# Earlier loading of the gate, bias and residual rows around the last projection groups, with the matching Vector-engine work rearranged

A Trainium2 kernel in raw Bass, reviewed for correctness before it was run.

## The reference

~~~python
import jax, jax.numpy as jnp
from jax import lax
import numpy as np
D_MODEL = 1024
BATCH = 1
SEQ = 128
DEPTH = 1
DEC_BATCH = 1
DEC_SEQ = 512
PAST_LEN = 128
GRID_W = 64
D_RNN = D_MODEL
RNN_HEADS = 16
RNN_BLOCK = D_RNN // RNN_HEADS
RG_CONV_W = 4
RG_C = 8.0
D_CONV = D_MODEL
CONV_K = 31
N_EXPERTS = 16
EC_CAPACITY = 2
D_FF_E = 2 * D_MODEL
D_IN = D_RNN + 2 * D_CONV + 2 * D_MODEL
EPS = 1e-6
kernel_name = 'hybrid_rglru_conformer_ecmoe_diffusion_step'
def rmsnorm(x, g):
    xf = x.astype(jnp.float32)
    y = xf * lax.rsqrt(jnp.mean(xf * xf, axis=-1, keepdims=True) + EPS)
    return (y * g.astype(jnp.float32)).astype(x.dtype)
def layernorm(x, g, b):
    xf = x.astype(jnp.float32)
    mu = jnp.mean(xf, axis=-1, keepdims=True)
    var = jnp.mean(jnp.square(xf - mu), axis=-1, keepdims=True)
    y = (xf - mu) * lax.rsqrt(var + EPS)
    return (y * g.astype(jnp.float32) + b.astype(jnp.float32)).astype(x.dtype)
def dwconv_seq(u, w, b, pad_l, pad_r):
    C = u.shape[-1]
    y = lax.conv_general_dilated(u, w[:, None, :].astype(u.dtype), window_strides=(1,),
                                 padding=[(pad_l, pad_r)],
                                 dimension_numbers=('NWC', 'WIO', 'NWC'),
                                 feature_group_count=C)
    return y + b.astype(u.dtype)
def dwconv_grid_vertical(u, w, b):
    B, L, C = u.shape
    rows = L // GRID_W
    ug = u.reshape(B, rows, GRID_W, C)
    y = lax.conv_general_dilated(ug, w[:, None, None, :].astype(u.dtype), window_strides=(1, 1),
                                 padding=[(CONV_K // 2, CONV_K // 2), (0, 0)],
                                 dimension_numbers=('NHWC', 'HWIO', 'NHWC'),
                                 feature_group_count=C)
    return y.reshape(B, L, C) + b.astype(u.dtype)
def _lru_combine(left, right):
    a1, b1 = left
    a2, b2 = right
    return a1 * a2, a2 * b1 + b2
def rglru_direction(xc, gate_w, gate_b, lam, h0, reverse):
    B, L, R = xc.shape
    xh = xc.reshape(B, L, RNN_HEADS, RNN_BLOCK)
    gates = jnp.einsum('blhi,ghij->gblhj', xh, gate_w.astype(jnp.float32)).reshape(2, B, L, R)
    gates = gates + gate_b.astype(jnp.float32)[:, None, None, :]
    r = jax.nn.sigmoid(gates[0])
    i = jax.nn.sigmoid(gates[1])
    log_a = -RG_C * r * jax.nn.softplus(-lam.astype(jnp.float32))
    a = jnp.exp(log_a)
    bterm = jnp.sqrt(-jnp.expm1(2.0 * log_a)) * (i * xc)
    a_cum, h_zero = lax.associative_scan(_lru_combine, (a, bterm), reverse=reverse, axis=1)
    h = a_cum * h0[:, None, :] + h_zero
    h_last = h[:, 0] if reverse else h[:, -1]
    return h, h_last
def rglru_branch(xr, h0_f, h0_b, conv_w, conv_b, gate_w, gate_b, lam):
    pad_l = RG_CONV_W // 2
    xc = dwconv_seq(xr, conv_w, conv_b, pad_l, RG_CONV_W - 1 - pad_l).astype(jnp.float32)
    h_f, last_f = rglru_direction(xc, gate_w[0], gate_b[0], lam[0], h0_f.astype(jnp.float32), False)
    h_b, last_b = rglru_direction(xc, gate_w[1], gate_b[1], lam[1], h0_b.astype(jnp.float32), True)
    return (h_f + h_b).astype(xr.dtype), last_f, last_b
def conformer_branch(xv, xg, grid, dw_w, dw_b, ln_g, ln_b):
    u = xv * jax.nn.sigmoid(xg)
    if grid:
        u = dwconv_grid_vertical(u, dw_w, dw_b)
    else:
        u = dwconv_seq(u, dw_w, dw_b, CONV_K // 2, CONV_K // 2)
    return jax.nn.silu(layernorm(u, ln_g, ln_b))
def ec_moe(v, w_router, w_e1, w_e3, w_e2):
    B, n, D = v.shape
    cap = EC_CAPACITY * n // N_EXPERTS
    affin = jax.nn.softmax((v @ w_router).astype(jnp.float32), axis=-1)
    g, idx = lax.top_k(jnp.swapaxes(affin, 1, 2), cap)
    xe = jax.vmap(lambda xb, ib: xb[ib])(v, idx)
    hdn = jax.nn.silu(jnp.einsum('becd,edf->becf', xe, w_e1)) * jnp.einsum('becd,edf->becf', xe, w_e3)
    ye = jnp.einsum('becf,efd->becd', hdn, w_e2) * g[..., None].astype(v.dtype)
    out = jax.vmap(lambda ib, yb: jnp.zeros((n, D), yb.dtype).at[ib.reshape(-1)].add(yb.reshape(-1, D)))(idx, ye)
    return out
def trunk_layer(x, mod, h0_f, h0_b, grid, norm1_g, norm2_g, w_in, rnn_conv_w, rnn_conv_b,
                rnn_gate_w, rnn_gate_b, rnn_lambda, w_rnn_out, conv_dw_w, conv_dw_b,
                conv_ln_g, conv_ln_b, w_conv_out, w_out, w_router, w_e1, w_e3, w_e2):
    sh1, sc1, g1, sh2, sc2, g2 = jnp.split(mod[:, None, :].astype(x.dtype), 6, axis=-1)
    u = rmsnorm(x, norm1_g) * (1 + sc1) + sh1
    z = u @ w_in
    xr, xv, xg, ga, gb = jnp.split(z, [D_RNN, D_RNN + D_CONV, D_RNN + 2 * D_CONV,
                                      D_RNN + 2 * D_CONV + D_MODEL], axis=-1)
    y_a, last_f, last_b = rglru_branch(xr, h0_f, h0_b, rnn_conv_w, rnn_conv_b,
                                       rnn_gate_w, rnn_gate_b, rnn_lambda)
    y_b = conformer_branch(xv, xg, grid, conv_dw_w, conv_dw_b, conv_ln_g, conv_ln_b)
    merged = jax.nn.sigmoid(ga) * (y_a @ w_rnn_out) + jax.nn.sigmoid(gb) * (y_b @ w_conv_out)
    x = x + g1 * (merged @ w_out)
    v = rmsnorm(x, norm2_g) * (1 + sc2) + sh2
    x = x + g2 * ec_moe(v, w_router, w_e1, w_e3, w_e2)
    return x, last_f, last_b
def setup_inputs(seed: int = 0) -> dict:
    key = jax.random.key(seed)
    ks = jax.random.split(key, 32)
    f32 = jnp.float32
    nrm = lambda k, shape, s: jax.random.normal(k, shape, f32) * s
    u = jax.random.uniform(ks[12], (DEPTH, 2, D_RNN), f32, minval=0.9, maxval=0.999)
    a0 = u ** (1.0 / RG_C)
    lam = jnp.log(a0) - jnp.log1p(-a0)
    return {
        'x_prompt': nrm(ks[0], (BATCH, SEQ, D_MODEL), 1.0),
        'x_sample': nrm(ks[1], (DEC_BATCH, DEC_SEQ, D_MODEL), 1.0),
        'state_rglru': nrm(ks[2], (DEC_BATCH, DEPTH, 2, D_RNN), 0.5),
        'c': nrm(ks[3], (DEC_BATCH, D_MODEL), 1.0),
        'c_ctx': nrm(ks[4], (D_MODEL,), 1.0),
        'norm1_g': 1.0 + nrm(ks[5], (DEPTH, D_MODEL), 0.02),
        'norm2_g': 1.0 + nrm(ks[6], (DEPTH, D_MODEL), 0.02),
        'w_mod': nrm(ks[7], (DEPTH, D_MODEL, 6 * D_MODEL), 0.5 * D_MODEL ** -0.5),
        'b_mod': nrm(ks[8], (DEPTH, 6 * D_MODEL), 0.01),
        'w_in': nrm(ks[9], (DEPTH, D_MODEL, D_IN), D_MODEL ** -0.5),
        'rnn_conv_w': nrm(ks[10], (DEPTH, RG_CONV_W, D_RNN), RG_CONV_W ** -0.5),
        'rnn_conv_b': nrm(ks[11], (DEPTH, D_RNN), 0.01),
        'rnn_gate_w': nrm(ks[13], (DEPTH, 2, 2, RNN_HEADS, RNN_BLOCK, RNN_BLOCK), RNN_BLOCK ** -0.5),
        'rnn_gate_b': nrm(ks[14], (DEPTH, 2, 2, D_RNN), 0.01),
        'rnn_lambda': lam,
        'w_rnn_out': nrm(ks[15], (DEPTH, D_RNN, D_MODEL), D_RNN ** -0.5),
        'conv_dw_w': nrm(ks[16], (DEPTH, CONV_K, D_CONV), CONV_K ** -0.5),
        'conv_dw_b': nrm(ks[17], (DEPTH, D_CONV), 0.01),
        'conv_ln_g': 1.0 + nrm(ks[18], (DEPTH, D_CONV), 0.02),
        'conv_ln_b': nrm(ks[19], (DEPTH, D_CONV), 0.01),
        'w_conv_out': nrm(ks[20], (DEPTH, D_CONV, D_MODEL), D_CONV ** -0.5),
        'w_out': nrm(ks[21], (DEPTH, D_MODEL, D_MODEL), D_MODEL ** -0.5),
        'w_router': nrm(ks[22], (DEPTH, D_MODEL, N_EXPERTS), D_MODEL ** -0.5),
        'w_e1': nrm(ks[23], (DEPTH, N_EXPERTS, D_MODEL, D_FF_E), D_MODEL ** -0.5),
        'w_e3': nrm(ks[24], (DEPTH, N_EXPERTS, D_MODEL, D_FF_E), D_MODEL ** -0.5),
        'w_e2': nrm(ks[25], (DEPTH, N_EXPERTS, D_FF_E, D_MODEL), D_FF_E ** -0.5),
        'final_norm_g': 1.0 + nrm(ks[26], (D_MODEL,), 0.02),
    }
def reference(x_prompt, x_sample, state_rglru, c, c_ctx, norm1_g, norm2_g, w_mod, b_mod, w_in,
              rnn_conv_w, rnn_conv_b, rnn_gate_w, rnn_gate_b, rnn_lambda, w_rnn_out,
              conv_dw_w, conv_dw_b, conv_ln_g, conv_ln_b, w_conv_out, w_out, w_router,
              w_e1, w_e3, w_e2, final_norm_g):
    x = x_prompt
    bp = x.shape[0]
    zeros_h = jnp.zeros((bp, D_RNN), jnp.float32)
    ctx_states = []
    for l in range(DEPTH):
        lp = (norm1_g[l], norm2_g[l], w_in[l], rnn_conv_w[l], rnn_conv_b[l], rnn_gate_w[l],
              rnn_gate_b[l], rnn_lambda[l], w_rnn_out[l], conv_dw_w[l], conv_dw_b[l],
              conv_ln_g[l], conv_ln_b[l], w_conv_out[l], w_out[l], w_router[l],
              w_e1[l], w_e3[l], w_e2[l])
        mod_ctx = jax.nn.silu(c_ctx)[None, :] @ w_mod[l] + b_mod[l]
        x, last_f, last_b = trunk_layer(x, mod_ctx, zeros_h, zeros_h, False, *lp)
        ctx_states.append(jnp.stack([last_f, last_b], axis=1).astype(x_prompt.dtype))
    y_prompt = rmsnorm(x, final_norm_g)
    new_state_rglru = jnp.stack(ctx_states, axis=1)
    x = x_sample
    for l in range(DEPTH):
        lp = (norm1_g[l], norm2_g[l], w_in[l], rnn_conv_w[l], rnn_conv_b[l], rnn_gate_w[l],
              rnn_gate_b[l], rnn_lambda[l], w_rnn_out[l], conv_dw_w[l], conv_dw_b[l],
              conv_ln_g[l], conv_ln_b[l], w_conv_out[l], w_out[l], w_router[l],
              w_e1[l], w_e3[l], w_e2[l])
        mod = jax.nn.silu(c) @ w_mod[l] + b_mod[l]
        x, _, _ = trunk_layer(x, mod, state_rglru[:, l, 0], state_rglru[:, l, 1], True, *lp)
    y_sample = rmsnorm(x, final_norm_g)
    return (y_prompt, y_sample, new_state_rglru)
_drawn_inputs = setup_inputs
def setup_inputs(seed=0):
    import zlib
    import numpy as np
    out = dict(_drawn_inputs(seed))
    spreads = {}
    factors = {'norm1_g': 5.482,
     'norm2_g': 8.0,
     'rnn_gate_b': 8.0,
     'conv_dw_b': 8.0,
     'conv_ln_g': 8.0,
     'conv_ln_b': 8.0,
     'final_norm_g': 2.781}
    for name, (base, spread) in spreads.items():
        noise = np.random.default_rng([zlib.crc32(name.encode()), seed]).standard_normal(out[name].shape)
        drawn = base * np.exp(spread * noise) if base else spread * noise
        out[name] = __import__('jax').numpy.asarray(drawn.astype(out[name].dtype))
    for name, factor in factors.items():
        out[name] = (out[name] * factor).astype(out[name].dtype)
    return out
~~~

## The kernel before

This version passed the check below.

Parts that the change does not touch are left out, as marked.

~~~python
from contextlib import ExitStack
import concourse.bass as bass
from concourse import mybir
P = 128
D = 1024
KD = D // P
NP, NS = 128, 512
N = NP + NS
NT = N // P
HALF = N // 2
GRID_W = 64
GRID_H = NS // GRID_W
TAPS4 = 4
TAPS31 = 31
MID = TAPS31 // 2
E = 16
FF = 2 * D
KF = FF // P
CAP_P = 2 * NP // E
CAP_S = 2 * NS // E
CAP = CAP_S + CAP_P
DIN = 5 * D
EPS = 1e-6
RG_C = 8.0
S0 = NP + 3
LX = 644
LXP = LX + TAPS4
ALU = mybir.AluOpType
ACT = mybir.ActivationFunctionType
AX = mybir.AxisListType
# ... lines 31 to 34 left out
G_STATE, G_RCB, G_CDB, G_RCW, G_GB, G_LAM, G_CDW, G_NLAM = 0, 2, 3, 4, 8, 12, 14, 45
NG = 47
NCOLS = C_TAB + 8 * NG
SLOT = 4096
NSLOT = 6
WA_OFF = 0
TEMPS = 2 * SLOT
GATE_BANKS = (4, 0, 6, 2)
MOE_SLOTS = [0, 1, 2, 3, 4, 5]
# ... lines 44 to 70 left out
def trunk_layer(nc, a):
# ... lines 72 to 84 left out
    mod_rows = nc.dram_tensor("mod_rows", [4, 6 * D], F32, kind="Internal").ap()
    xn_dram = nc.dram_tensor("xn_dram", [N, D], F32, kind="Internal").ap()
    acc_dram = nc.dram_tensor("acc_dram", [N, D], F32, kind="Internal").ap()
    with ExitStack() as ctx:
        place = {}
        def sb(name, shape, dt=F32):
            place[name] = -(-nc.sbuf_base // 32) * 32
            return ctx.enter_context(nc.sbuf_tensor(name, shape, dt))
        def rounded(name, under, at, *shape):
            return nc.alloc_sbuf_tensor_at(name, [P, *shape], F32R, offset=place[under] + 4 * at)
        def sem(name):
            return ctx.enter_context(nc.semaphore(name))
# ... lines 97 to 133 left out
        ps = ctx.enter_context(nc.psum_tensor("ps", [P, 8, 512], F32))
        turned_merged = ps[:, 5:7, :].rearrange("p b c -> p (b c)")[:, 0:N]
        def flat(t):
            return t[:, :, :].rearrange("p a b -> p (a b)")
        ya_f, cu_f = flat(ya), flat(cu)
        def slot(s, n=1):
            return ring[:, s * SLOT:(s + n) * SLOT]
# ... lines 141 to 155 left out
        at = 16 * LX
        glu = temps(at, 2, N)
        cv = temps(at + 2 * N, 2, N)
        xc = temps(at + 4 * N, 2, LX)
        ln_mu = gw[:, :, :, :].rearrange("p a b c -> p (a b c)")[:, 0:N]
        ln_rs = ring[:, 2 * SLOT:2 * SLOT + N]
        at = 2 * SLOT + D
        merged = ring[:, at:at + NT * D].rearrange("p (t d) -> p t d", t=NT)
        vT = ring[:, at:at + N * KD].rearrange("p (k c) -> p k c", k=KD)
        gate_rows2 = [ring[:, at + NT * D + 512 * t:at + NT * D + 512 * (t + 1)] for t in range(NT)]
        m_hi = rounded("m_hi", "ring", at + NT * D, KD, N)
        y_hi = rounded("y_hi", "ring", at + 2 * NT * D, KD, N)
        u_hi = rounded("u_hi", "xr", 0, KD, N)
        u_lo = rounded("u_lo", "uT", 0, KD, N)
        m_lo = rounded("m_lo", "uT", 0, KD, N)
        a_lo = rounded("a_lo", "ring", WA_OFF, 3, KD, 256)
        a_hi = [rounded(f"a_hi{n}", "ring", c, KD, 256) for n, c in enumerate((6 * D, 22 * D))]
        ya_lo = rounded("ya_lo", "ya", 0, KD, N)
        yb_lo = rounded("yb_lo", "cu", 0, KD, N)
        xn2 = ring[:, at + 2 * NT * D:at + 3 * NT * D].rearrange("p (t d) -> p t d", t=NT)
        b_raw = ring[:, 2 * D:6 * D].rearrange("p (n k c) -> p n k c", n=4, k=2)
        b_lo = rounded("b_lo", "ring", 2 * D, 4, 2, 512)
        b_hi = [rounded(f"b_hi{n}", "ring", c, 2, 512) for n, c in enumerate((0, D, 6 * D, 7 * D))]
        gate_rows = [flat(sg)[:, 0:512], flat(sg)[:, 512:1024], flat(xpad)[:, 0:512], flat(xpad)[:, 512:1024], flat(vecs)]
        xn1 = cu_f.rearrange("p (t d) -> p t d", t=NT)
        mod_row = ya_f[0:4, 0:2 * D]
        mod_lo = rounded("mod_lo", "ring", 0, 4, 2, 2 * D)
        mod_hi = rounded("mod_hi", "ring", 4 * SLOT, 2, 2, 2 * D)
        g1b = cu_f[:, 0:2 * D].rearrange("p (s d) -> p s d", s=2)
        bias1 = cu_f[:, 2 * D:3 * D]
        bias2 = cu_f[:, 3 * D:4 * D]
        g1b_lo = ya_f[:, D:3 * D].rearrange("p (s d) -> p s d", s=2)
        g2b_lo = ya_f[0:CAP, 3 * D:4 * D]
        prod = cu_f[:, 4 * D:5 * D].rearrange("p (b c) -> p b c", b=2)
        g2b = ya_f[0:CAP, 0:D]
        xe = ya_f[0:CAP, D:2 * D]
        ye = ya_f[0:CAP, 2 * D:3 * D]
        xeT = ya_f[:, 3 * D:3 * D + KD * CAP].rearrange("p (k c) -> p k c", k=KD)
        xe_hi = rounded("xe_hi", "ya", 3 * D + KD * CAP, KD, CAP)
        xe_lo = rounded("xe_lo", "ya", 3 * D, KD, CAP)
        h_hi = rounded("h_hi", "cu", 3 * D, KF, CAP)
        h_lo = rounded("h_lo", "sg", 0, KF, CAP)
        w_hi = [rounded("w_hi0", "uT", 0, 4, D), rounded("w_hi1", "xr", 0, 4, D)]
        ring_lo = rounded("ring_lo", "ring", 0, NSLOT, 4, D)
        hs = cu_f[0:CAP, 0:FF]
        gf = cu_f[:, 2 * D:3 * D]
        vec_loaded = sem("vec_loaded")
        x_loaded = sem("x_loaded")
        wr_loaded = sem("wr_loaded")
        consts_ready = sem("consts_ready")
        cols_turned = sem("cols_turned")
        cols_ready = sem("cols_ready")
        c_loaded = sem("c_loaded")
        c_turned = sem("c_turned")
        silu_ready = sem("silu_ready")
        silu_split = sem("silu_split")
        exp_lam_ready = sem("exp_lam_ready")
        decay_ready = sem("decay_ready")
        mod_loaded = [sem(f"mod_loaded{s}") for s in range(8)]
        mod_hi_ready = sem("mod_hi_ready")
        mod_split = sem("mod_split")
        mod_used = sem("mod_used")
        mod_row_ready = sem("mod_row_ready")
        mod_row_stored = sem("mod_row_stored")
        mod_tiled = sem("mod_tiled")
        mod_turned = sem("mod_turned")
# ... lines 222 to 251 left out
        lru_done = sem("lru_done")
        last_turned = sem("last_turned")
        last_ready = sem("last_ready")
        state_stored = sem("state_stored")
        ln_summed = sem("ln_summed")
        ln_centred = sem("ln_centred")
        ln_squared = sem("ln_squared")
        ln_sq_used = sem("ln_sq_used")
        ln_var = sem("ln_var")
        ln_root = sem("ln_root")
        ln_scaled = sem("ln_scaled")
        a_hi_ready = sem("a_hi_ready")
        a_split = sem("a_split")
        x_reloaded = sem("x_reloaded")
        piece_loaded = [sem(f"piece_loaded{n}") for n in range(4)]
        piece_hi = sem("piece_hi")
        piece_split = sem("piece_split")
        piece_used = sem("piece_used")
        tile_done = sem("tile_done")
        gate_ready = sem("gate_ready")
        m_ready = sem("m_ready")
        y_hi_ready = sem("y_hi_ready")
        y_split = sem("y_split")
        u_hi_ready = sem("u_hi_ready")
        u_split = sem("u_split")
        yb_hi_ready = sem("yb_hi_ready")
        yb_split = sem("yb_split")
        mt_turned = sem("mt_turned")
        mt_hi_ready = sem("mt_hi_ready")
        mt_split = sem("mt_split")
        rows_loaded = sem("rows_loaded")
        rows_ready = sem("rows_ready")
        x2_ready = sem("x2_ready")
        ssq2_ready = sem("ssq2_ready")
        ms2_ready = sem("ms2_ready")
        root2_ready = sem("root2_ready")
        r2_ready = sem("r2_ready")
        xn2_ready = sem("xn2_ready")
        rows_stored = sem("rows_stored")
        vt_turned = sem("vt_turned")
        vt_dve = sem("vt_dve")
        vt_act = sem("vt_act")
        logit_done = sem("logit_done")
        lg_ready = sem("lg_ready")
        lg_turned = sem("lg_turned")
        max_ready = sem("max_ready")
        exp_ready = sem("exp_ready")
        soft_ready = sem("soft_ready")
        soft_turned = sem("soft_turned")
        top_ready = sem("top_ready")
        top_turned = sem("top_turned")
        idx_ready = sem("idx_ready")
        w_loaded = [sem(f"w_loaded{s}") for s in range(NSLOT)]
        unit_hi = sem("unit_hi")
        unit_split = sem("unit_split")
        unit_used = sem("unit_used")
        xe_modulated = sem("xe_modulated")
        xe_hi_ready = sem("xe_hi_ready")
        h_hi_ready = sem("h_hi_ready")
        xe_loaded = sem("xe_loaded")
        xe_turned = sem("xe_turned")
# ... lines 313 to 332 left out
        GROUPS = [(w_in, 3 * D), (w_in, 3 * D + 512), (w_ro, 0), (w_ro, 512),
                  (w_in, 4 * D), (w_co, 0), (w_in, 4 * D + 512), (w_co, 512), (w_out, 0), (w_out, 512)]
        GATES, MERGES = (0, 1, 4, 6), (2, 3, 5, 7)
        BANKS = [0, 1, 2, 3, 4, 7]
        def piece_done(eng, q):
            if q % 4 == 3:
                eng.wait_ge(tile_done, NT * (q // 4 + 1))
            else:
                eng.wait_ge(piece_used, 3 * (q // 4) + q % 4 + 1)
        def tile_bank(n):
# ... lines 343 to 357 left out
        def _(eng):
# ... lines 359 to 370 left out
                        eng.dma_start(gw[64 * half:64 * half + 64, t, :, 64 * half:64 * half + 64],
                                      gate_w[:, :, bass.ds(i * 4 + (2 * t + half), 1), :].rearrange("i g h j -> i g (h j)"))\
                            .then_inc(gw_loaded, 16)
            for n in range(4):
                load_mod(n)
            for t in range(NT):
                eng.dma_start(xr[:, t, :], x_prompt if t == 0 else x_sample[t - 1]).then_inc(x_loaded, 16)
            eng.dma_start(wr[:, :, :], w_router).then_inc(wr_loaded, 16)
            for n in range(4, 12):
                load_mod(n)
            eng.wait_ge(mod_used, 2 * 9 + 2)
            for kind in range(3):
                load_a(0, kind)
            eng.wait_ge(consts_ready, 4)
            load_gates(0)
            with eng.Fori(0, 3) as i:
                for kind, done in enumerate((xr_done, xv_done, xg_done)):
                    eng.wait_ge(done, i * 2 + 2)
                    load_a(i + 1, kind)
                eng.wait_ge(gate_done, i * 8 + 8)
                load_gates(i + 1)
            def load_piece(q):
                w, c = GROUPS[q // 4]
                eng.dma_start(b_raw[:, q % 4, :, :], w[:, 2 * (q % 4):2 * (q % 4) + 2, c:c + 512]).then_inc(piece_loaded[q % 4], 16)
            for q in range(36):
                if q < 4:
                    eng.wait_ge(xg_done if q >= 2 else xv_done, 8)
                else:
                    piece_done(eng, q - 4)
                load_piece(q)
                if q == 12:
                    eng.wait_ge(last_ready, 1)
                    eng.dma_start(a["new_state"][0, 0].rearrange("s (k p) -> (s k) p", p=P), last_t[:, :]).then_inc(state_stored, 16)
            eng.wait_ge(tile_done, NT * 8)
            eng.wait_ge(mod_row_stored, 16 * 3)
            for g, first in ((g1b, 0), (g1b_lo, 2)):
                for s in range(2):
                    eng.dma_start(g[:, s, :], mod_rows[first + s:first + s + 1, 2 * D:3 * D].broadcast_to([P, D]))\
                        .then_inc(rows_loaded, 16)
            eng.dma_start(bias1, a["b_mod"][0:1, 2 * D:3 * D].broadcast_to([P, D])).then_inc(rows_loaded, 16)
            eng.dma_start(bias2, a["b_mod"][0:1, 5 * D:6 * D].broadcast_to([P, D])).then_inc(rows_loaded, 16)
            for g, first in ((g2b, 0), (g2b_lo, 2)):
                for s, lo, hi in ((1, 0, CAP_S), (0, CAP_S, CAP)):
                    eng.dma_start(g[lo:hi, :], mod_rows[first + s:first + s + 1, 5 * D:6 * D].broadcast_to([hi - lo, D]))\
                        .then_inc(rows_loaded, 16)
            def load_chunk(e, m):
                eng.dma_start(chunk(m), chunk_source(e, m)).then_inc(w_loaded[MOE_SLOTS[m % NSLOT]], 16)
            for q in range(36, 40):
                piece_done(eng, q - 4)
                load_piece(q)
                if q == 36:
                    for t in range(NT):
                        eng.dma_start(xr[:, t, :], x_prompt if t == 0 else x_sample[t - 1]).then_inc(x_reloaded, 16)
            eng.wait_ge(tile_done, NT * 10)
            load_chunk(0, 0)
            load_chunk(0, 1)
            eng.wait_ge(logit_done, NT)
            load_chunk(0, 2)
            load_chunk(0, 3)
            eng.wait_ge(vt_turned, NT)
            eng.wait_ge(rows_stored, 16 * 2 * NT)
            load_chunk(0, 4)
            load_chunk(0, 5)
            eng.dma_start(gf, a["final_norm_g"].rearrange("(o d) -> o d", o=1).broadcast_to([P, D])).then_inc(gf_loaded, 16)
            with eng.Fori(0, E - 1) as i:
                for n in range(12):
                    m = (n + NSLOT) % 12
                    e = i + (n + NSLOT) // 12
                    if m < 8:
                        w = (w_e1, w_e3)[m // 2 % 2][bass.ds(e, 1), :, :, :].rearrange("e p k f -> p (e k) f")
                        src = w[:, 4 * (m % 2):4 * (m % 2) + 4, (m // 4) * D:(m // 4 + 1) * D]
                    else:
                        src = w_e2_rows[:, bass.ds(e * 4 + (m - 8), 1), :, :].rearrange("p q k f -> p (q k) f")
                    product_done(eng, i, n)
                    eng.dma_start(chunk(m), src).then_inc(w_loaded[MOE_SLOTS[m % NSLOT]], 16)
            for m in range(NSLOT, 12):
                product_done(eng, E - 1, m - NSLOT)
                load_chunk(E - 1, m)
            eng.wait_ge(scattered, 16 * E)
            for t in range(NT):
                eng.dma_start(xr[:, t, :], acc_dram[P * t:P * t + P, :]).then_inc(fin_loaded[t], 16)
            for t in range(NT):
                eng.wait_ge(out_ready, t + 1)
                eng.dma_start(a["y_prompt"][0] if t == 0 else a["y_sample"][0].rearrange("(t p) d -> t p d", p=P)[t - 1],
                              xr[:, t, :]).then_inc(out_stored, 16)
            eng.wait_ge(out_stored, 16 * NT)
            eng.wait_ge(state_stored, 16)
        @block.gpsimd
        def _(eng):
# ... lines 460 to 471 left out
            def rows_of(v):
                return v.rearrange("(r p) -> r p", p=P)
            vec_in(C_BMOD, 0, rows_of(a["b_mod"][0]))
            vec_in(C_N1, 0, rows_of(a["norm1_g"][0]))
            vec_in(C_N2, 0, rows_of(a["norm2_g"][0]))
# ... lines 477 to 487 left out
            for i in range(3):
                eng.wait_ge(mod_row_ready, i + 1)
                eng.dma_start(mod_rows[:, i * (2 * D):(i + 1) * (2 * D)], mod_row).then_inc(mod_row_stored, 16)
            with eng.Fori(0, 4) as i:
                for n in range(4):
# ... lines 493 to 509 left out
            with eng.Fori(0, E) as i:
# ... lines 511 to 516 left out
                eng.indirect_dma_start(out=acc_dram, out_offset=bass.IndirectOffsetOnAxis(ap=idx_s[:, 0:1], axis=0),
                                       in_=ye, in_offset=None, compute_op=ALU.add).then_inc(scattered, 16)
                step.restart()
                eng.wait_ge(scattered, i * 16 + 16)
        @block.scalar
        def _(eng):
# ... lines 523 to 537 left out
            def mod_sums(i):
                eng.wait_ge(mod_used, 8 * i + 8)
                if i:
                    eng.wait_ge(mod_row_stored, 16 * i)
                    eng.wait_ge(mod_turned, i)
                b = 4 * (i % 2)
# ... lines 544 to 549 left out
            for t in range(NT):
                if t:
                    eng.wait_ge(ssq_ready, t)
                eng.activation(xn1[:, t, :], xr[:, t, :], ACT.Square, accum_out=rstat[:, 0, t:t + 1]).then_inc(ssq_ready, 1)
            eng.wait_ge(ms_ready, 1)
            eng.activation(rstat[:, 2, :], rstat[:, 1, :], ACT.Sqrt).then_inc(root_ready, 1)
# ... lines 556 to 558 left out
            for t in range(NT):
                eng.activation(xn1[:, t, :], xr[:, t, :], ACT.Copy, scale=rstat[:, 3, t:t + 1]).then_inc(xn1_ready, 1)
            mod_high(6)
            def ut_part(k):
# ... lines 563 to 584 left out
            eng.wait_ge(consts_ready, 4)
            def a_high(i, kind, first=False):
                eng.wait_ge(wa_loaded[kind], i * 16 + 16)
                if kind == 2:
# ... lines 589 to 600 left out
            def piece_high(q):
                eng.wait_ge(piece_loaded[q % 4], 16 * (q // 4 + 1))
                if q < 4:
                    eng.wait_ge(xr_done if q < 2 else xg_done, 8)
                else:
                    piece_done(eng, q - 4)
                eng.activation(b_hi[q % 4][:, :, :], b_raw[:, q % 4, :, :], ACT.Copy).then_inc(piece_hi, 1)
            def gates_of(g):
                n = GATES.index(g)
                for t in range(NT):
                    eng.wait_ge(tile_done, NT * g + t + 1)
                    if n >= 2:
                        eng.wait_ge(m_ready, NT * (0, 2)[n - 2] + t + 1)
# ... lines 614 to 703 left out
            for g in range(3, 7):
                if g == 4:
                    eng.wait_ge(tile_done, NT * 4)
                    yb_high(0, 4)
                piece_high(4 * g + 4)
# ... lines 709 to 729 left out
            def norm_rows(t):
                eng.wait_ge(x2_ready, NT + t + 1)
                if t:
                    eng.wait_ge(xn2_ready, t)
                eng.activation(xn2[:, t, :], xr[:, t, :], ACT.Square, accum_out=rstat[:, 0, t:t + 1]).then_inc(ssq2_ready, 1)
                eng.wait_ge(ms2_ready, t + 1)
                eng.activation(rstat[:, 2, t:t + 1], rstat[:, 1, t:t + 1], ACT.Sqrt).then_inc(root2_ready, 1)
                eng.wait_ge(r2_ready, t + 1)
                eng.activation(xn2[:, t, :], xr[:, t, :], ACT.Copy, scale=rstat[:, 3, t:t + 1]).then_inc(xn2_ready, 1)
                eng.wait_ge(xn2_ready, t + 1)
                eng.dma_start(xn_dram[P * t:P * t + P, :], xn2[:, t, :]).then_inc(rows_stored, 16)
                eng.dma_start(acc_dram[P * t:P * t + P, :], xr[:, t, :]).then_inc(rows_stored, 16)
            def modulate_half(t):
                eng.wait_ge(vt_turned, t + 1)
# ... lines 744 to 799 left out
            for t in range(NT + 1):
                if t < NT:
                    eng.wait_ge(fin_loaded[t], 16)
                    if t >= 2:
                        eng.wait_ge(fin_ssq, t - 1)
                    eng.activation(xn1[:, t % 2, :], xr[:, t, :], ACT.Square, accum_out=rstat[:, 0, t:t + 1]).then_inc(fin_ssq, 1)
                if t:
                    eng.wait_ge(fin_ms, t)
                    eng.activation(rstat[:, 2, t - 1:t], rstat[:, 1, t - 1:t], ACT.Sqrt).then_inc(fin_root, 1)
        @block.vector
        def _(eng):
            step = Steps(eng, dve_step)
            def inverse_root(ssq_sem, n, ms_sem, root_sem, t0, t1):
                eng.wait_ge(ssq_sem, n)
                eng.tensor_scalar(rstat[:, 1, t0:t1], rstat[:, 0, t0:t1], 1.0 / D, EPS, ALU.mult, ALU.add).then_inc(ms_sem, 1)
            def mod_low(n):
                for half in range(2):
# ... lines 817 to 828 left out
            def modulated(dst, v, c):
                eng.wait_ge(modc_ready, 1 if v == 1 else 3)
                for s in range(2):
                    ins = eng.scalar_tensor_tensor(out=dst[:, :, s], in0=modc[:, v * KD:v * KD + KD, s], scalar=1.0,
                                                   in1=cols[:, c:c + KD], op0=ALU.add, op1=ALU.mult)
                ins.then_inc(a12_ready, 1)
                eng.wait_ge(a12_ready, 1 if v == 1 else 2)
            eng.wait_ge(silu_ready, 1)
            eng.tensor_tensor(silu_parts[:, :, 2:4].rearrange("p k s -> p s k"), silu_c[:, :, 0:2].rearrange("p k s -> p s k"),
# ... lines 838 to 890 left out
            eng.wait_ge(decay_ready, 1)
            eng.wait_ge(mod_row_stored, 48)
            table = cols[:, C_TAB:NCOLS].rearrange("p (g c) -> p g c", c=KD)
            ranges = conv_ranges()
            step.restart()
            def a_low(i, kind):
                eng.wait_ge(a_hi_ready, i * 3 + (kind + 1))
                eng.tensor_tensor(a_lo[:, kind, :, :], wa(kind), a_hi[kind % 2][:, :, :].bitcast(F32), ALU.subtract)\
                    .then_inc(a_split, 1)
            def piece_low(q):
                eng.wait_ge(piece_hi, q + 1)
                eng.tensor_tensor(b_lo[:, q % 4, :, :], b_raw[:, q % 4, :, :], b_hi[q % 4][:, :, :].bitcast(F32), ALU.subtract)\
# ... lines 903 to 911 left out
            def dve_channels(i, final):
                eng.tensor_copy(cur[:, :, :], table[:, :, bass.ds(i * 2, 2)]).then_inc(cur_ready, 1)
                eng.wait_ge(cur_ready, i + 1)
                for k in range(1, TAPS4):
                    for t in range(2):
                        if k == 1:
                            eng.wait_ge(tap0_ready, i * 2 + (t + 1))
                        else:
                            step.wait(0 if k == TAPS4 - 1 and t == 1 else 1)
                        ins = eng.scalar_tensor_tensor(out=xc[:, t, :], in0=xpad[:, t, k:k + LX], scalar=cur[:, G_RCW + k, t:t + 1],
                                                       in1=xc[:, t, :], op0=ALU.mult, op1=ALU.add)
# ... lines 923 to 939 left out
                for n, (k, lo, hi, s) in enumerate(ranges):
                    if n == len(ranges) // 2:
                        next_low(i, final, 1, (2, 3))
                    for t in range(2):
                        eng.wait_ge(dve_step, behind[t, lo < NP])
                        ins = eng.scalar_tensor_tensor(out=cv[:, t, lo:hi], in0=glu[:, t, lo + s:hi + s],
                                                       scalar=cur[:, G_CDW + k, t:t + 1], in1=cv[:, t, lo:hi],
# ... lines 947 to 953 left out
                for n in range(4):
                    t, d = n // 2, n % 2
                    eng.wait_ge(decay_sq, i * 4 + (n + 1))
                    eng.scalar_tensor_tensor(out=lr_q[:, t, d, :], in0=lr_q[:, t, d, :], scalar=1.0, in1=lr_r[:, t, d, :],
                                             op0=ALU.add, op1=ALU.mult).then_inc(in_sq, 1)
                for n in range(4):
                    t, d = n // 2, n % 2
# ... lines 961 to 990 left out
            def centre(k0, k1):
                for k in range(k0, k1):
                    eng.tensor_tensor(cu[:, k, :], cu[:, k, :], ln_mu, ALU.add).then_inc(ln_centred, 1)
            def yb_low(k0, k1):
                for k in range(k0, k1):
                    eng.wait_ge(yb_hi_ready, k + 1)
                    eng.tensor_tensor(yb_lo[:, k, :], cu[:, k, :], y_hi[:, k, :].bitcast(F32), ALU.subtract).then_inc(yb_split, 1)
            def merge_tiles(g):
                order = MERGES.index(g)
                rows = gate_rows2 if g == 3 else gate_rows
                for t in range(NT):
                    n = NT * g + t
                    eng.wait_ge(tile_done, n + 1)
                    eng.wait_ge(gate_ready, NT * order + t + 1)
                    m = merged[:, t, 512 * (order % 2):512 * (order % 2) + 512]
                    if g < 4:
                        eng.tensor_tensor(m, rows[t], ps[:, tile_bank(n), :], ALU.mult).then_inc(m_ready, 1)
                    else:
                        step.did(eng.tensor_tensor(rows[t], rows[t], ps[:, tile_bank(n), :], ALU.mult))
                        step.wait()
                        eng.tensor_tensor(m, m, rows[t], ALU.add).then_inc(m_ready, 1)
            piece_low(7)
            for h in range(2):
                eng.wait_ge(y_hi_ready, h + 1)
                eng.tensor_tensor(ya_lo[:, 4 * h:4 * h + 4, :], ya[:, 4 * h:4 * h + 4, :], y_hi[:, 4 * h:4 * h + 4, :].bitcast(F32),
                                  ALU.subtract).then_inc(y_split, 1)
            piece_low(8)
            piece_low(9)
            eng.wait_ge(last_turned, 1)
            eng.tensor_copy(last_t[:, :], ps[0:16, 7, 0:P]).then_inc(last_ready, 1)
# ... lines 1021 to 1023 left out
            centre(0, 4)
            piece_low(10)
            centre(4, 8)
            for q in range(11, 14):
                piece_low(q)
            eng.wait_ge(ln_sq_used, KD)
            eng.tensor_scalar(ln_rs.rearrange("p (h c) -> p h c", h=2), ps[:, 5:7, 0:HALF], 1.0 / D, EPS, ALU.mult, ALU.add)\
                .then_inc(ln_var, 1)
            merge_tiles(2)
            piece_low(14)
            piece_low(15)
            eng.wait_ge(ln_root, 1)
            step.did(eng.reciprocal(ln_rs, ln_rs))
            eng.wait_ge(ln_centred, KD)
            for g in range(3, 7):
                if g == 4:
                    yb_low(0, 4)
                piece_low(4 * g + 4)
                if g == 3:
                    step.wait()
                    for k in range(KD):
                        eng.tensor_tensor(cu[:, k, :], cu[:, k, :], ln_rs, ALU.mult).then_inc(ln_scaled, 1)
                if g == 4:
                    yb_low(4, 8)
                piece_low(4 * g + 5)
                if g in MERGES:
                    merge_tiles(g)
                piece_low(4 * g + 6)
                piece_low(4 * g + 7)
            def merged_low(k):
                eng.wait_ge(mt_hi_ready, k + 1)
                eng.tensor_tensor(m_lo[:, k, :], turned_merged, m_hi[:, k, :].bitcast(F32), ALU.subtract).then_inc(mt_split, 1)
            for k in range(4):
                merged_low(k)
                if k == 2:
                    merge_tiles(7)
                piece_low(32 + k)
            merged_low(4)
            piece_low(36)
            merged_low(5)
            merged_low(6)
            piece_low(37)
            merged_low(7)
            piece_low(38)
            eng.wait_ge(rows_loaded, 16 * 10)
            step.did(eng.tensor_tensor(g1b, g1b, g1b_lo, ALU.add))
            step.did(eng.tensor_tensor(g2b, g2b, g2b_lo, ALU.add))
            step.wait()
            for s in range(2):
                step.did(eng.tensor_tensor(g1b[:, s, :], g1b[:, s, :], bias1, ALU.add))
            eng.tensor_tensor(g2b, g2b, bias2[0:CAP, :], ALU.add).then_inc(rows_ready, 1)
            step.wait()
            def residual(h, t):
                n = NT * (8 + h) + t
                eng.wait_ge(tile_done, n + 1)
                b = 5 + t % 2 if h else tile_bank(n)
                x = xr[:, t, 512 * h:512 * h + 512]
                step.did(eng.tensor_tensor(prod[:, t % 2, :], ps[:, b, :], g1b[:, min(t, 1), 512 * h:512 * h + 512], ALU.mult))
                step.wait()
                eng.tensor_tensor(x, x, prod[:, t % 2, :], ALU.add).then_inc(x2_ready, 1)
            def modulate_half(t):
                eng.wait_ge(vt_turned, t + 1)
                for k in range(4):
                    ins = eng.tensor_scalar(vT[:, k, P * t:P * t + P], ps[:, 2 * (t % 2), P * k:P * k + P],
                                            a2[:, k, min(t, 1):min(t, 1) + 1], modc[:, 24 + k, min(t, 1):min(t, 1) + 1],
                                            ALU.mult, ALU.add)
                ins.then_inc(vt_dve, 1)
            def logits(t):
                eng.wait_ge(logit_done, t + 1)
                eng.tensor_copy(lg[:, P * t:P * t + P], ps[0:E, 4, P * (t % 4):P * (t % 4) + P]).then_inc(lg_ready, 1)
            eng.wait_ge(x_reloaded, 16 * NT)
            for t in range(NT):
                residual(0, t)
            piece_low(39)
            for t in range(NT):
                residual(1, t)
                inverse_root(ssq2_ready, t + 1, ms2_ready, root2_ready, t, t + 1)
                eng.wait_ge(root2_ready, t + 1)
                eng.reciprocal(rstat[:, 3, t:t + 1], rstat[:, 2, t:t + 1]).then_inc(r2_ready, 1)
                if t:
                    modulate_half(t - 1)
                if t >= 2:
                    logits(t - 2)
            modulate_half(NT - 1)
            logits(NT - 2)
            logits(NT - 1)
            eng.wait_ge(lg_turned, 1)
            step.did(eng.tensor_reduce(sstat[:, 2, :], ps[:, 5, 0:16 * NT].rearrange("p (t e) -> p t e", e=E), AX.X, ALU.max))
            step.wait()
            eng.tensor_scalar(sstat[:, 0, :], sstat[:, 2, :], -1.0, None, ALU.mult).then_inc(max_ready, 1)
            eng.wait_ge(exp_ready, NT)
            step.did(eng.reciprocal(sstat[:, 2, :], sstat[:, 1, :]))
            step.wait()
            for t in range(NT):
                eng.tensor_scalar(soft[:, t, :], soft[:, t, :], sstat[:, 2, t:t + 1], None, ALU.mult).then_inc(soft_ready, 1)
            eng.wait_ge(soft_turned, NT)
            step.did(eng.tensor_copy(lg[:, 0:NP], ps[0:E, 6, 0:NP]))
            step.did(eng.tensor_copy(lg[:, NP:N], ps[0:E, 7, :]))
            step.wait()
            for rows, first, rounds in ((lg[:, NP:N], 0, CAP_S // 8), (lg[:, 0:NP], CAP_S, CAP_P // 8)):
                for r in range(rounds):
                    best = gates_e[:, first + 8 * r:first + 8 * r + 8]
                    step.did(eng.max(best, rows))
                    step.wait()
                    step.did(eng.max_index(idx[:, first + 8 * r:first + 8 * r + 8], best, rows))
                    if r < rounds - 1:
                        step.wait()
                        step.did(eng.match_replace(rows, best, rows, -1.0))
                        step.wait()
            step.wait()
            step.did(eng.tensor_scalar(idx_f[:, 0:CAP_S], idx[:, 0:CAP_S], float(NP), None, ALU.add))
            eng.tensor_copy(idx_f[:, CAP_S:CAP], idx[:, CAP_S:CAP]).then_inc(top_ready, 1)
            eng.wait_ge(top_turned, 1)
            eng.tensor_copy(idx_t[:, 0:E], ps[0:CAP, 0, 0:E]).then_inc(idx_ready, 1)
            eng.tensor_copy(idx_t[:, E:E + 1], ps[0:CAP, 0, E - 1:E]).then_inc(idx_ready, 1)
            eng.tensor_copy(gate_t[:, :], ps[0:CAP, 0, E:2 * E]).then_inc(idx_ready, 1)
            eng.wait_ge(idx_ready, 3)
            eng.wait_ge(rows_ready, 1)
            def modulate_xe():
                for k in range(KD):
                    b, c = 6 + k // 4, CAP * (k % 4)
                    for s, lo, hi in ((1, 0, CAP_S), (0, CAP_S, CAP)):
                        ins = eng.tensor_scalar(xeT[:, k, lo:hi], ps[:, b, c + lo:c + hi], a2[:, k, s:s + 1],
                                                modc[:, 24 + k, s:s + 1], ALU.mult, ALU.add)
                ins.then_inc(xe_modulated, 1)
            def split_piece(i, m):
# ... lines 1150 to 1165 left out
            def split_h(i, half):
                eng.wait_ge(h_hi_ready, i * 2 + (half + 1))
                hi, lo = (x[:, 8 * half:8 * half + 8, :].rearrange("p (b k) c -> p b (k c)", b=2) for x in (h_hi, h_lo))
                eng.tensor_tensor(lo, ps[:, 6:8, 0:4 * CAP], hi.bitcast(F32), ALU.subtract).then_inc(hT_ready, 1)
            def output(i):
                product_done(eng, i, 11)
                gate = gate_t[:, E - 1:E] if type(i) is int else gate_t[:, bass.ds(i, 1)]
                eng.scalar_tensor_tensor(out=ye.rearrange("c (b f) -> c b f", b=2), in0=ps[0:CAP, 4:6, :], scalar=gate,
                                         in1=g2b.rearrange("c (b f) -> c b f", b=2), op0=ALU.mult, op1=ALU.mult)\
# ... lines 1175 to 1209 left out
        def _(eng):
# ... lines 1211 to 1303 left out
            def products(g, p, x_hi, x_lo):
                q = 4 * g + p
                eng.wait_ge(piece_split, q + 1)
                for t in range(NT):
# ... lines 1308 to 1315 left out
                    if p == 3:
                        ins.then_inc(tile_done, 1)
                if p < 3:
                    ins.then_inc(piece_used, 1)
            def turn_merged(k):
                eng.wait_ge(m_ready, NT * (3 if k < 4 else 4))
                if k:
                    eng.wait_ge(mt_split, k)
# ... lines 1324 to 1359 left out
            for k in range(KD):
# ... lines 1361 to 1363 left out
                for t in range(NT):
# ... lines 1365 to 1370 left out
                    if k == KD - 1:
                        ins.then_inc(tile_done, 1)
                if k in (1, 3, 5):
                    ins.then_inc(piece_used, 1)
                if 1 <= k <= 4:
                    turn_merged(k + 3)
            def last_products(t):
                if t >= 2:
                    eng.wait_ge(x2_ready, NT + t - 1)
                for k in range(KD):
                    if t == 0 and k % 2 == 0:
                        eng.wait_ge(piece_split, 37 + k // 2)
                    for n, (x, w) in enumerate(((m_hi, b_hi[k // 2][:, k % 2, :]), (m_hi, b_lo[:, k // 2, k % 2, :]),
                                                (m_lo, b_hi[k // 2][:, k % 2, :]))):
                        ins = eng.matmul(ps[:, 5 + t % 2, :], x[:, k, P * t:P * t + P], w,
                                         start=k == 0 and n == 0, stop=k == KD - 1 and n == 2)
                ins.then_inc(tile_done, 1)
            def turn_normed(t):
                eng.wait_ge(xn2_ready, t + 1)
# ... lines 1390 to 1406 left out
            for t in range(NT):
                last_products(t)
                if t == 2:
                    eng.wait_ge(x2_ready, NT)
                if t >= 2:
                    turn_normed(t - 2)
# ... lines 1413 to 1443 left out
            with eng.Fori(0, E) as i:
                eng.wait_ge(xeT_ready, i + 1)
                def rows_times(m, bank, x_hi, x_lo, k0, first, last_one):
                    eng.wait_ge(unit_split, units(i, m))
                    for kk in range(4):
# ... lines 1449 to 1476 left out
_INS = ["x_prompt", "x_sample", "state_rglru", "c", "c_ctx", "norm1_g", "norm2_g", "w_mod", "b_mod", "w_in",
        "rnn_conv_w", "rnn_conv_b", "rnn_gate_w", "rnn_gate_b", "rnn_lambda", "w_rnn_out", "conv_dw_w", "conv_dw_b",
        "conv_ln_g", "conv_ln_b", "w_conv_out", "w_out", "w_router", "w_e1", "w_e3", "w_e2", "final_norm_g"]
_OUTS = [("y_prompt", (1, NP, D)), ("y_sample", (1, NS, D)), ("new_state", (1, 1, 2, D))]
def kernel(**inputs):
# ... lines 1482 to 1486 left out
    for name in _INS:
        x = np.ascontiguousarray(inputs[name])
        arrays[f"in_{name}"] = x
        args[name] = nc.dram_tensor(f"in_{name}", x.shape, mybir.dt.from_np(x.dtype), kind="ExternalInput").ap()
    for name, shape in _OUTS:
        args[name] = nc.dram_tensor(f"out_{name}", shape, F32, kind="ExternalOutput").ap()
# ... lines 1493 to 1496 left out
~~~

## The change

The change takes row loads off the critical path just before the output projection. The rows for the MoE gate and the low halves of the mixer gate are fetched at piece 20, into `ya`, which is idle by then. The original `x` is reloaded during pieces 32 to 35, and only three row loads still wait for `cu` to come free. The Vector engine finishes `g2b` inside the merged-split loop and splits piece 39 before the last two first-half residual tiles, so that the Tensor engine can finish the first tile of the final group sooner.

~~~diff
--- before.py
+++ after.py
@@ -182,9 +182,9 @@
         mod_lo = rounded("mod_lo", "ring", 0, 4, 2, 2 * D)
         mod_hi = rounded("mod_hi", "ring", 4 * SLOT, 2, 2, 2 * D)
         g1b = cu_f[:, 0:2 * D].rearrange("p (s d) -> p s d", s=2)
         bias1 = cu_f[:, 2 * D:3 * D]
-        bias2 = cu_f[:, 3 * D:4 * D]
+        bias2 = ya_f[0:CAP, 4 * D:5 * D]
         g1b_lo = ya_f[:, D:3 * D].rearrange("p (s d) -> p s d", s=2)
         g2b_lo = ya_f[0:CAP, 3 * D:4 * D]
         prod = cu_f[:, 4 * D:5 * D].rearrange("p (b c) -> p b c", b=2)
         g2b = ya_f[0:CAP, 0:D]
@@ -278,8 +278,9 @@
         yb_split = sem("yb_split")
         mt_turned = sem("mt_turned")
         mt_hi_ready = sem("mt_hi_ready")
         mt_split = sem("mt_split")
+        slot_rows_loaded = sem("slot_rows_loaded")
         rows_loaded = sem("rows_loaded")
         rows_ready = sem("rows_ready")
         x2_ready = sem("x2_ready")
         ssq2_ready = sem("ssq2_ready")
@@ -397,31 +398,33 @@
                     eng.wait_ge(xg_done if q >= 2 else xv_done, 8)
                 else:
                     piece_done(eng, q - 4)
                 load_piece(q)
+                if q == 20:
+                    eng.wait_ge(mod_row_stored, 16 * 3)
+                    for s in range(2):
+                        eng.dma_start(g1b_lo[:, s, :], mod_rows[2 + s:3 + s, 2 * D:3 * D].broadcast_to([P, D]))\
+                            .then_inc(slot_rows_loaded, 16)
+                    for g, first in ((g2b, 0), (g2b_lo, 2)):
+                        for s, lo, hi in ((1, 0, CAP_S), (0, CAP_S, CAP)):
+                            eng.dma_start(g[lo:hi, :], mod_rows[first + s:first + s + 1, 5 * D:6 * D].broadcast_to([hi - lo, D]))\
+                                .then_inc(slot_rows_loaded, 16)
+                    eng.dma_start(bias2, a["b_mod"][0:1, 5 * D:6 * D].broadcast_to([CAP, D])).then_inc(slot_rows_loaded, 16)
+                for t in {32: (0,), 33: (1,), 34: (2,), 35: (3, 4)}.get(q, ()):
+                    eng.dma_start(xr[:, t, :], x_prompt if t == 0 else x_sample[t - 1]).then_inc(x_reloaded, 16)
                 if q == 12:
                     eng.wait_ge(last_ready, 1)
                     eng.dma_start(a["new_state"][0, 0].rearrange("s (k p) -> (s k) p", p=P), last_t[:, :]).then_inc(state_stored, 16)
-            eng.wait_ge(tile_done, NT * 8)
-            eng.wait_ge(mod_row_stored, 16 * 3)
-            for g, first in ((g1b, 0), (g1b_lo, 2)):
-                for s in range(2):
-                    eng.dma_start(g[:, s, :], mod_rows[first + s:first + s + 1, 2 * D:3 * D].broadcast_to([P, D]))\
-                        .then_inc(rows_loaded, 16)
+            piece_done(eng, 32)
+            load_piece(36)
+            for part in range(2):
+                eng.dma_start(g1b[:, part, :], mod_rows[part:part + 1, 2 * D:3 * D].broadcast_to([P, D])).then_inc(rows_loaded, 16)
             eng.dma_start(bias1, a["b_mod"][0:1, 2 * D:3 * D].broadcast_to([P, D])).then_inc(rows_loaded, 16)
-            eng.dma_start(bias2, a["b_mod"][0:1, 5 * D:6 * D].broadcast_to([P, D])).then_inc(rows_loaded, 16)
-            for g, first in ((g2b, 0), (g2b_lo, 2)):
-                for s, lo, hi in ((1, 0, CAP_S), (0, CAP_S, CAP)):
-                    eng.dma_start(g[lo:hi, :], mod_rows[first + s:first + s + 1, 5 * D:6 * D].broadcast_to([hi - lo, D]))\
-                        .then_inc(rows_loaded, 16)
             def load_chunk(e, m):
                 eng.dma_start(chunk(m), chunk_source(e, m)).then_inc(w_loaded[MOE_SLOTS[m % NSLOT]], 16)
-            for q in range(36, 40):
+            for q in range(37, 40):
                 piece_done(eng, q - 4)
                 load_piece(q)
-                if q == 36:
-                    for t in range(NT):
-                        eng.dma_start(xr[:, t, :], x_prompt if t == 0 else x_sample[t - 1]).then_inc(x_reloaded, 16)
             eng.wait_ge(tile_done, NT * 10)
             load_chunk(0, 0)
             load_chunk(0, 1)
             eng.wait_ge(logit_done, NT)
@@ -1057,31 +1060,33 @@
                 merged_low(k)
                 if k == 2:
                     merge_tiles(7)
                 piece_low(32 + k)
+                if k == 0:
+                    eng.wait_ge(slot_rows_loaded, 16 * 7)
+                    step.did(eng.tensor_tensor(g2b, g2b, g2b_lo, ALU.add))
+                    step.wait()
+                    eng.tensor_tensor(g2b, g2b, bias2, ALU.add).then_inc(rows_ready, 1)
             merged_low(4)
             piece_low(36)
             merged_low(5)
             merged_low(6)
             piece_low(37)
             merged_low(7)
-            piece_low(38)
-            eng.wait_ge(rows_loaded, 16 * 10)
+            eng.wait_ge(rows_loaded, 16 * 3)
             step.did(eng.tensor_tensor(g1b, g1b, g1b_lo, ALU.add))
-            step.did(eng.tensor_tensor(g2b, g2b, g2b_lo, ALU.add))
             step.wait()
             for s in range(2):
                 step.did(eng.tensor_tensor(g1b[:, s, :], g1b[:, s, :], bias1, ALU.add))
-            eng.tensor_tensor(g2b, g2b, bias2[0:CAP, :], ALU.add).then_inc(rows_ready, 1)
-            step.wait()
+            piece_low(38)
             def residual(h, t):
                 n = NT * (8 + h) + t
                 eng.wait_ge(tile_done, n + 1)
                 b = 5 + t % 2 if h else tile_bank(n)
                 x = xr[:, t, 512 * h:512 * h + 512]
-                step.did(eng.tensor_tensor(prod[:, t % 2, :], ps[:, b, :], g1b[:, min(t, 1), 512 * h:512 * h + 512], ALU.mult))
+                step.did(eng.tensor_tensor(prod[:, n % 2, :], ps[:, b, :], g1b[:, min(t, 1), 512 * h:512 * h + 512], ALU.mult))
                 step.wait()
-                eng.tensor_tensor(x, x, prod[:, t % 2, :], ALU.add).then_inc(x2_ready, 1)
+                eng.tensor_tensor(x, x, prod[:, n % 2, :], ALU.add).then_inc(x2_ready, 1)
             def modulate_half(t):
                 eng.wait_ge(vt_turned, t + 1)
                 for k in range(4):
                     ins = eng.tensor_scalar(vT[:, k, P * t:P * t + P], ps[:, 2 * (t % 2), P * k:P * k + P],
@@ -1091,11 +1096,13 @@
             def logits(t):
                 eng.wait_ge(logit_done, t + 1)
                 eng.tensor_copy(lg[:, P * t:P * t + P], ps[0:E, 4, P * (t % 4):P * (t % 4) + P]).then_inc(lg_ready, 1)
             eng.wait_ge(x_reloaded, 16 * NT)
+            step.wait()
             for t in range(NT):
+                if t == 3:
+                    piece_low(39)
                 residual(0, t)
-            piece_low(39)
             for t in range(NT):
                 residual(1, t)
                 inverse_root(ssq2_ready, t + 1, ms2_ready, root2_ready, t, t + 1)
                 eng.wait_ge(root2_ready, t + 1)
~~~

## The check

The check is the build for the chip, then a run in the instruction-level simulator with its race detector on. The run must end, and the outputs must be finite and agree with the reference within bounds. The ways it can end:

A. it passes
B. a data race: two accesses to the same memory (SBUF, PSUM or DRAM) that nothing orders, a PSUM bank conflict among them
C. a semaphore race: a wait that different increments can meet, or an increment or clear that is not ordered with a wait and can change what the wait sees
D. deadlock or hang: instructions wait on each other for ever, whether the build finds the cycle, the simulator stops, or the run times out
E. NaN or inf turns up in an output or on the way
F. wrong values: finite, but they differ from the reference by more than the check allows
G. a read of memory that was never written or still holds another tile's data, or an access out of bounds
H. the build refuses the kernel: no space, an operand or instruction that the hardware rules do not allow, or a check of the builder such as low-precision accumulation
I. the chip stops the program with an error

## The review, before the run

**`ya` overwritten at q = 20.** `g1b_lo`, `g2b`, `g2b_lo` and `bias2` now land in `ya` while projection groups are still running. The last reader of `ya` is PE, through `ya_lo`, for the two `w_ro` groups (2 and 3).
- Before `load_piece(20)` the queue runs `piece_done(eng, 16)`, which is `piece_used >= 13`.
- Groups 0 to 3 supply 12 increments, so the 13th is group 4's first piece. Matmuls complete in order, so groups 2 and 3 are finished.
- The ACT and DVE accesses to `ya` precede PE through `y_hi_ready` and `y_split`.
- `mod_row` also lay in `ya`; `mod_row_stored` at 48 is waited for.

**Layout.** `ya_f` has 5·1024 columns. `g2b` takes 0:D, `g1b_lo` D:3D, `g2b_lo` 3D:4D and `bias2` 4D:5D, all disjoint.
- Later `xe_hi` covers 3D+640 to 4D+256 and overlaps `g2b_lo` and `bias2`. It should follow `xe_modulated`, which DVE raises after `eng.wait_ge(rows_ready, 1)`.
- `xe` and `ye` overlap `g1b_lo`. That read is closed by `step.wait()` long before `idx_ready`.
- `rows_ready` no longer implies that `g1b_lo` was read. The visible chain does not need it to.

**`xr` reloaded at q = 32 to 35.** `u_hi` lives in `xr` and serves `w_in` groups 0, 1, 4 and 6. `piece_done(eng, 28)` is `piece_used >= 22`, group 7's first piece, so group 6 is done.

**`cu` overwritten after piece 36.** `yb_lo` serves groups 5 and 7. `piece_done(eng, 32)` is `piece_used >= 25`, raised at k = 1 of group 8, so group 7 is done. This replaces `tile_done >= 40` soundly.

**Counts.**
- `slot_rows_loaded`: 2 + 4 + 1 = 7 DMAs against `16 * 7`.
- `rows_loaded`: 2 + 1 = 3 against `16 * 3`.
- `x_reloaded`: 1 + 1 + 1 + 2 = 5 against `16 * NT`.
- Every wait is for the full total, so no partial DMA completion can satisfy it.
- Row indices into `mod_rows` are unchanged: high rows 0 and 1, low rows 2 and 3.

**DVE dependences.** `g2b` is added, followed by `step.wait()`, before `bias2` is added. `g1b` follows the same pattern. Its two bias additions are covered by the new `step.wait()` after `x_reloaded`, before the first residual.

**`prod`.** This deserves the closest look.
- Previously piece 39 came after `residual(0, 4)`. `tile_done` 46 then ordered that residual's final read before `residual(1, 0)` reused half 0.
- Moving piece 39 removes that guarantee.
- With `n % 2`, n = 44 uses half 0 and n = 45 uses half 1. Half 1 was last read by n = 43's addition, which precedes n = 44's multiplication, and that multiplication is waited for.
- n = 46 returns to half 0 after n = 45's wait. The alternation holds across the seam.

**Deadlock.** `piece_low(39)` at t = 3 needs ACT's `piece_high(39)`, which needs `tile_done >= 45`.
- Group 8 runs k outside t and raises all five `tile_done` at k = 7. It needs pieces 32 to 35 and the merged splits, all earlier in DVE order, and no residual.
- `rows_loaded` depends only on `piece_used >= 25`. Its DMAs are issued before load 37, and `piece_low(37)` has already passed.

**PSUM.** `last_products(0)` and `last_products(1)` may now overlap `residual(0, 3)` and `residual(0, 4)`. They write banks 5 and 6. `BANKS` is [0, 1, 2, 3, 4, 7], so the first-half residuals should read elsewhere. `mt_split` has released banks 5 and 6. The transposes of normed rows, which reuse low banks, wait for `x2_ready >= NT` at t = 2.

**Other.** Shapes and dtypes match: `bias2` is now [CAP, D] and is used whole. The order of additions, and so the numerics, is unchanged.

**Least trust.** The early overwrite of `ya`, because some ACT lines between groups 3 and 7 are not shown and could use `ya` as scratch. No named view suggests that they do.

Chances: A 90%, B 4%, C 1%, D 2%, E 0.5%, F 1.5%, G 0.5%, H 0.4%, I 0.1%.

Forecast: A

## The result

The version passed the check.

## An earlier try

An earlier version of this change failed with a data race:

~~~text
RaceCondition: Single-core race (core 0)
WRITE(cu) without proper synchronization with prior op READ(cu) which is DVE instruction #689, but this WRITE is only synchronized with DVE instructions through #688.
Prior Instruction I-2382 : DVE TensorTensor wait:S[dve_step]>=21 out=[dt.float32@xr_set+4096:[[5120, 128], [1, 512]]] in=[dt.float32@xr_set+4096:[[5120, 128], [1, 512]], dt.float32@cu_set+4096:[[5120, 128], [1, 512]]] op=AluOpType.add  update:S[x2_ready]++1
Current Instruction I-2384 : DVE TensorTensor wait:S[tile_done]>=46 out=[dt.float32@cu_set+4096:[[5120, 128], [1, 512]]] in=[dt.float32@ps_set+2560:[[4096, 128], [1, 512]], dt.float32@cu_set+512:[[5120, 128], [1, 512]]] op=AluOpType.mult  update:S[dve_step]++1
~~~

From that version to this one:

~~~diff
--- before.py
+++ after.py
@@ -1077,21 +1077,21 @@
             step.wait()
             for s in range(2):
                 step.did(eng.tensor_tensor(g1b[:, s, :], g1b[:, s, :], bias1, ALU.add))
             piece_low(38)
             def residual(h, t):
                 n = NT * (8 + h) + t
                 eng.wait_ge(tile_done, n + 1)
                 b = 5 + t % 2 if h else tile_bank(n)
                 x = xr[:, t, 512 * h:512 * h + 512]
-                step.did(eng.tensor_tensor(prod[:, t % 2, :], ps[:, b, :], g1b[:, min(t, 1), 512 * h:512 * h + 512], ALU.mult))
+                step.did(eng.tensor_tensor(prod[:, n % 2, :], ps[:, b, :], g1b[:, min(t, 1), 512 * h:512 * h + 512], ALU.mult))
                 step.wait()
-                eng.tensor_tensor(x, x, prod[:, t % 2, :], ALU.add).then_inc(x2_ready, 1)
+                eng.tensor_tensor(x, x, prod[:, n % 2, :], ALU.add).then_inc(x2_ready, 1)
             def modulate_half(t):
                 eng.wait_ge(vt_turned, t + 1)
                 for k in range(4):
                     ins = eng.tensor_scalar(vT[:, k, P * t:P * t + P], ps[:, 2 * (t % 2), P * k:P * k + P],
                                             a2[:, k, min(t, 1):min(t, 1) + 1], modc[:, 24 + k, min(t, 1):min(t, 1) + 1],
                                             ALU.mult, ALU.add)
                 ins.then_inc(vt_dve, 1)
             def logits(t):
                 eng.wait_ge(logit_done, t + 1)
~~~

## Which parts matter

Each of these was run through the same check:

- the change without its part at lines 404 to 423 (from `eng.wait_ge(tile_done, NT * 8)`) of the kernel before: was refused by the build ("AssertionError: in_.size() = 131072, out.size() = 81920 in_.shape = (128, 1024), out.shape = (80, 1024) /   line 1510, in kernel: trunk_layer(nc, args) /   line 358, in trunk_layer: @block.sync")
- the change without its part at lines 1061 to 1070 (from `merged_low(4)`) of the kernel before: deadlocked ("DeadlockException: Deadlock detected! / simulate(): machine quiescent with 50 timeline(s) still parked — deadlock: /   core 0 I-1104: parked on DeviceAcquire { device: Engine { engine: Activation, component: WAIT_STAGE }, role: OTHER, parts: DeviceParts { mask: 65535, mode: 0 } }")

## Why

**`prod` across the seam.** This place decided between failing and passing. In the earlier try `residual` used `prod[:, t % 2, :]`. `NT` is 5, so `residual(0, 4)` and `residual(1, 0)` both used half 0.

The tool text fits that pair. The prior read adds into `xr_set+4096`, which is tile 4, first half. The later write waits for `tile_done` 46 and reads `ps_set+2560`, which is bank 5. The write was ordered only through DVE #688. The add, #689, was outside it.

In the kernel before, the same indices were safe through an indirect chain:
- `piece_low(39)` stood after `residual(0, 4)`.
- `last_products(0)` waits for `piece_split` 40 at k = 6.
- So `tile_done` 46 implied that the add had finished.

Moving the split to t == 3 cut that chain, because its increment now comes before the adds of tiles 3 and 4. With `n % 2` the index runs on through the seam: n = 44 takes half 0 and n = 45 takes half 1. Half 1 was last read by the add of n = 43. That add precedes the multiplication of n = 44, which `step.wait()` covers. Between the two versions shown only this index differs, and the new one passes.

**Loads and counts.** `slot_rows_loaded` gets 2 + 4 + 1 = 7 DMAs against `16 * 7`. `rows_loaded` gets 3 against `16 * 3`, and `x_reloaded` gets 5 against `16 * NT`.

One run left out the part that begins at `merged_low(4)`, and it deadlocked. In code order, the sync queue issues its three `rows_loaded` DMAs after `load_piece(36)` and no more. The DVE, after `piece_low(38)`, then waits for `16 * 10`. The count stops at 48, so that wait cannot be met. The message names a parked Activation instruction and not this wait, so the cause is read from the code.

The run without the sync-queue part stopped in the build. The old load sends 128 rows into the new `bias2` of 80 rows. It shows that the two edits belong together, and says nothing about ordering.

**Reuse of `ya`, `xr` and `cu`.** Each rests on in-order matmuls and a `piece_used` count.
- At q = 20 the count is 13, so the `w_ro` groups are done with `ya`. `mod_row_stored` covers the stores of the old `mod_row`.
- At q = 32 the count is 22, so group 6 is done with `u_hi` in `xr`.
- After `piece_done(eng, 32)` the count is 25, so group 7 is done with `yb_lo` in `cu`.

A load placed a group too early could overwrite an operand that PE still reads (not run).

**Progress.** `piece_low(39)` needs load 39 and `piece_high(39)`, which wait for `tile_done` 45. Group 8 raises that from pieces and merged splits that stand earlier in the DVE code. No residual is needed.

**`g1b` before the residuals.** The new `step.wait()` after the `x_reloaded` wait orders the two bias additions before the first multiplication. Leaving it out would leave that same-engine read unordered in the lines shown (not run).

**Not settled.** No run isolates the early `ya` load, the `xr` reload or the new `step.wait()`. `tile_bank` is left out. That the residuals of n = 43 and 44 avoid banks 5 and 6 rests on `BANKS` and on the pass.

## On a chip

The check counts a PSUM bank conflict as a data race and reported none, but it ran in the simulator, so it leaves open whether the wider overlap of `last_products` with the last first-half residuals is clean on a chip. The Trainium skill's page "PSUM — Partial Sum Buffer" says that two engines on one bank and quadrant at once raise an error, and in the lines shown it is `BANKS`, which lacks 5 and 6, that keeps them apart. Whether the earlier try's unordered reuse of `prod` would have given wrong numbers on a chip is shown by nothing here.

## The review in hindsight

The forecast was right. The step that decided it was the work on `prod`: "Half 1 was last read by n = 43's addition, which precedes n = 44's multiplication, and that multiplication is waited for." The review also saw that moving piece 39 "removes that guarantee", which is the mechanism the earlier try ran into with `t % 2`.

The deadlock argument and the three counts hold up as well. The run that deadlocked fits the `rows_loaded` total, though the part left out also holds the only shown `rows_ready` increment of the new version, and the message names neither wait.

The review closed with "Least trust. The early overwrite of `ya`", and the reason given was the unseen ACT lines, which is fair. The fragile place in the shown history was `prod`, whose ordering across the seam had come from the position of `piece_low(39)`, which the change moved. The review had said of it "This deserves the closest look" and found it ordered in this version, so the ranking is no error.

## What to carry to other kernels

When an instruction that raises a semaphore is moved earlier, list every reuse that its old position ordered by way of another engine; the failed try lost such an order on a buffer that the move did not name. A two-half buffer indexed by an inner counter repeats a half at the seam when the inner count is odd, and a running count removes that repeat; with either index, check that a wait stands between the last read of a half and its next write. When loads move from one semaphore to another, change the waited total in the same edit: a wait for 160 with three DMAs of 16 cannot be met.
